# A change to a kernel

A Trainium2 kernel in Tile for eight cores. Each change is traced through the code before it is run; then its result is given, and at the end why.

## The inputs

From the reference program:

~~~python
D_MODEL = 1024
BATCH = 1
SEQ = 512
DEPTH = 2
GRID_W = 64
CTX_LEN = 256
N_DIFF_HEADS = 6
DIFF_HEAD_DIM = 64
DIFF_V_DIM = 2 * DIFF_HEAD_DIM
N_FOURIER_GROUPS = 4
FOURIER_GROUP_DIM = 64
ATTN_QK_W = N_DIFF_HEADS * 2 * DIFF_HEAD_DIM
ATTN_V_W = N_DIFF_HEADS * DIFF_V_DIM
FOURIER_W = N_FOURIER_GROUPS * FOURIER_GROUP_DIM
EVEN_IN_W = 2 * ATTN_QK_W + ATTN_V_W + FOURIER_W
EVEN_MIX_W = ATTN_V_W + FOURIER_W
CONV_K = 3
N_EXPERTS = 16
EC_CAPACITY_FACTOR = 2
D_EXPERT = 1024
ROPE_BASE = 10000.0
Q_BLOCK = 128
EPS = 1e-6
N_EVEN = (DEPTH + 1) // 2
N_ODD = DEPTH // 2
kernel_name = 'hybrid_diffattn_fourier_shortconv_ecmoe_dit'
_drawn_inputs = setup_float32
def setup_float32(seed: int = 0) -> dict:
    key = jax.random.key(0)
    ks = jax.random.split(key, 24)
    def nrm(k, shape, s):
        return jax.random.normal(k, shape, jnp.float32) * s
    D = D_MODEL
    return {
        'x': nrm(ks[0], (BATCH, SEQ, D), 1.0),
        'c': nrm(ks[1], (BATCH, D), 1.0),
        'ctx': nrm(ks[2], (BATCH, CTX_LEN, D), 1.0),
        'c_ctx': nrm(ks[3], (D,), 1.0),
        'ada_w': nrm(ks[4], (DEPTH, D, 6 * D), 0.5 * D ** -0.5),
        'ada_b': nrm(ks[5], (DEPTH, 6 * D), 0.02),
        'norm_mix': 1.0 + nrm(ks[6], (DEPTH, D), 0.02),
        'norm_ffn': 1.0 + nrm(ks[7], (DEPTH, D), 0.02),
        'attn_w_in': nrm(ks[8], (N_EVEN, D, EVEN_IN_W), D ** -0.5),
        'attn_q_norm': 1.0 + nrm(ks[9], (N_EVEN, DIFF_HEAD_DIM), 0.02),
        'attn_k_norm': 1.0 + nrm(ks[10], (N_EVEN, DIFF_HEAD_DIM), 0.02),
        'lam_q1': nrm(ks[11], (N_EVEN, DIFF_HEAD_DIM), 0.1),
        'lam_k1': nrm(ks[12], (N_EVEN, DIFF_HEAD_DIM), 0.1),
        'lam_q2': nrm(ks[13], (N_EVEN, DIFF_HEAD_DIM), 0.1),
        'lam_k2': nrm(ks[14], (N_EVEN, DIFF_HEAD_DIM), 0.1),
        'attn_subln': 1.0 + nrm(ks[15], (N_EVEN, DIFF_V_DIM), 0.02),
        'attn_w_out': nrm(ks[16], (N_EVEN, EVEN_MIX_W, D), EVEN_MIX_W ** -0.5),
        'conv_w_in': nrm(ks[17], (N_ODD, D, 3 * D), D ** -0.5),
        'conv_w': nrm(ks[18], (N_ODD, CONV_K, D), CONV_K ** -0.5),
        'conv_w_out': nrm(ks[19], (N_ODD, D, D), D ** -0.5),
        'router_w': nrm(ks[20], (DEPTH, D, N_EXPERTS), D ** -0.5),
        'moe_w_gate': nrm(ks[21], (DEPTH, N_EXPERTS, D, D_EXPERT), D ** -0.5),
        'moe_w_up': nrm(ks[22], (DEPTH, N_EXPERTS, D, D_EXPERT), D ** -0.5),
        'moe_w_down': nrm(ks[23], (DEPTH, N_EXPERTS, D_EXPERT, D), D_EXPERT ** -0.5),
    }
def setup_float32(seed=0):
    import zlib
    import numpy as np
    out = dict(_drawn_inputs(seed))
    spreads = {}
    factors = {'norm_mix': 4.19,
     'norm_ffn': 6.275,
     'attn_q_norm': 8.0,
     'attn_k_norm': 8.0,
     'lam_k1': 6.627,
     'lam_q2': 7.221,
     'lam_k2': 8.0,
     'attn_subln': 8.0}
    for name, (base, spread) in spreads.items():
        noise = np.random.default_rng([zlib.crc32(name.encode()), seed]).standard_normal(out[name].shape)
        drawn = base * np.exp(spread * noise) if base else spread * noise
        out[name] = __import__('jax').numpy.asarray(drawn.astype(out[name].dtype))
    for name, factor in factors.items():
        out[name] = (out[name] * factor).astype(out[name].dtype)
    return out
def setup_inputs():
    return {k: jnp.asarray(v).astype(jnp.bfloat16) for k, v in setup_float32(0).items()}
~~~

## The kernel

This version passes the check below. Parts that the changes do not touch are left out, as marked.

~~~python
import numpy as np
from concourse import mybir
import concourse.bass as bass
F = mybir.dt
ACT = mybir.ActivationFunctionType
ALU = mybir.AluOpType
AX = mybir.AxisListType
GROUPS = [list(range(8))]
EPS = 1e-6
def input_shard_spec():
    a = ("core_a", "core_b", "hbm")
    return {
        "moe_w_gate": (None, a, None, None),
        "moe_w_up": (None, a, None, None),
        "moe_w_down": (None, a, None, None),
        "ada_w": (None, None, a),
        "ada_b": (None, a),
        "conv_w": (None, None, a),
    }
def _tables():
    p = np.arange(128)
    block = (p[:, None] // 64 == p[None, :] // 64).astype(np.float32)
# ... lines 23 to 39 left out
    dft = np.concatenate([np.cos(ang), np.sin(ang)], 1).astype(np.float16)
    dft = dft.reshape(4, 128, 1024).transpose(1, 0, 2)
# ... lines 42 to 53 left out
def kernel(tc, ins, outs):
# ... lines 55 to 62 left out
    V, S, P, T, Q = nc.vector, nc.scalar, nc.gpsimd, nc.tensor, nc.sync
    pid = nc.partition_id()
    es = contextlib.ExitStack()
    with es:
# ... lines 67 to 69 left out
        def big(shape, dt, name):
            return ps.tile(shape, dt, name=name, tag="big", bufs=3)
        last = {}
        def chained(q, inst):
            prev = last.get(q)
            if prev is not None:
                tc.add_manual_dep(inst.ins, prev, mybir.DependencyInfo(mybir.DependencyClass.NoSync, mybir.DependencyReason.DATA))
            last[q] = inst.ins.name
            return inst
        def ld(out, in_):
            return chained("q", Q.dma_start(out=out, in_=in_))
        def sml(shape, dt, name):
            return ps.tile(shape, dt, name=name, tag="sml", bufs=2)
        def busy(n, get=big):
            w = get([128, 512], F.float32, "busy")
            for _ in range(n):
                chained("pe", T.matmul(w[:], lhsT=ones_h[:], rhs=ones_h[:, 0:1].to_broadcast([128, 512]), start=True, stop=True, skip_group_check=True))
        def exchange(jobs, shared):
            with tc.collective(replica_groups=GROUPS, shared_outs=[s[:] for s in shared], sems=len(jobs)) as cc:
                for sem, (o, i, kw, acq) in zip(cc.sems, jobs):
                    inc = cc.remote_dma_broadcast_einops(o, i, remote_sem=sem, **kw)
                    cc.wait_inc(sem, inc, acquire=[acq])
        def col(ap, shape):
            return ap.unsqueeze(2).to_broadcast(shape)
        c32 = cp.tile([128, NC32], F.float32, name="c32")
        rows = cp.tile([32, 128], F.bfloat16, name="rows")
        rows2 = cp.tile([32, 128], F.bfloat16, name="rows2")
        ident_b = cp.tile([128, 128], F.bfloat16, name="ident_b")
        ident_h = cp.tile([128, 128], F.float16, name="ident_h")
        adaw = cp.tile([128, 8, 768], F.bfloat16, name="adaw", tag="adaw")
        adab = cp.tile([1, 2, 768], F.bfloat16, name="adab")
# ... lines 101 to 103 left out
        for n in range(4):
            ld(adaw[:, 2 * n:2 * n + 2], asrc[:, 2 * n:2 * n + 2])
        chained("act0", S.dma_start(out=rows[16:32], in_=ins["norm_mix"][:].rearrange("l (k p) -> (l k) p", p=128)))
        chained("act0", S.dma_start(out=adab[:], in_=ins["ada_b"][:].unsqueeze(0)))
        S.preload_act_table_set("natural_log_exp_and_others")
        at = tc.sbuf_pool(name="attn", bufs=1)
        A = at.__enter__()
        xs = A.tile([128, 6, 1024], F.bfloat16, name="xs", tag="T1")
        xsrc = ins["x"][0].rearrange("(i p) d -> p i d", p=128)
        ld(xs[:, 0:2], xsrc[:, 0:2])
        win = cp.tile([128, 8, 384], F.bfloat16, name="win", tag="T3")
        wf = A.tile([128, 8, 64], F.bfloat16, name="wf")
        t64 = A.tile([64, 64], F.float16, name="t64")
        xo = cp.tile([64, 1024], F.bfloat16, name="xo", tag="x2a")
        lamv = cp.tile([1, 4, 64], F.bfloat16, name="lamv")
# ... lines 119 to 125 left out
        epsc = cp.tile([128, 1], F.float32, name="epsc")
        V.memset(epsc[:], EPS)
        idf = A.tile([128, 128], F.float32, name="idf", tag="nhi")
        ident_ = cp.tile([128, 128], F.float32, name="ident")
        ident = ident_[:]
        P.iota(idf[:], pattern=[[1, 128]], base=0, channel_multiplier=-1, allow_small_or_imprecise_dtypes=True)
        V.tensor_scalar(ident_b[:], idf[:], 0.0, None, op0=ALU.is_equal)
        V.tensor_scalar(ident_h[:], idf[:], 0.0, None, op0=ALU.is_equal)
        V.tensor_scalar(ident, idf[:], 0.0, None, op0=ALU.is_equal)
        mean_b = cp.tile([128, 128], F.bfloat16, name="mean_b")
        V.memset(mean_b[:], 1.0 / 1024)
        ones_h = cp.tile([128, 128], F.float16, name="ones_h")
        V.memset(ones_h[:], 1.0)
        onesr = cp.tile([1, 128], F.float32, name="onesr")
        V.memset(onesr[:], 1.0)
        epsw = cp.tile([4, 128], F.bfloat16, name="epsw")
        V.memset(epsw[:], 64 * EPS / 3)
        prm_ps = sml([128, 64], F.bfloat16, "prm_ps")
        T.transpose(prm_ps[:, 0:32], rows[:], ident_b[0:32, 0:32])
        prm = cp.tile([128, 64], F.float32, name="prm")
# ... lines 146 to 149 left out
        sl = cp.tile([128, 16], F.float32, name="sl")
        S.activation(sl[:], cvec, ACT.Exp, scale=-1.0)
        V.tensor_scalar_add(sl[:], sl[:], 1.0)
        V.reciprocal(sl[:], sl[:])
        V.tensor_mul(sl[:], sl[:], cvec)
        cv = cp.tile([128, 4, 8], F.bfloat16, name="cv")
# ... lines 156 to 158 left out
        bsel = cp.tile([1, 4], F.bfloat16, name="bsel")
        V.memset(bsel[:], 0.0)
        V.memset(bsel[:, 0:1], 1.0)
        V.memset(bsel[:, 2:3], 1.0)
        def ada_mm(l, wt, nv, mm):
            ad = sml([128, 6, 2 * nv], F.float32, "ad")
            for k in range(8):
                for j in range(6):
                    mm(ad[:, j], lhsT=wt[:, k, j * 128:(j + 1) * 128], rhs=cv[:, 0:2 * nv, k], start=(k == 0 and j == 0), stop=False, skip_group_check=True)
            for j in range(6):
                mm(ad[:, j], lhsT=adab[0:1, l, j * 128:(j + 1) * 128], rhs=bsel[:, 0:2 * nv], start=False, stop=True, skip_group_check=True)
            adl = cp.tile([128, 6, nv], F.float32, name=f"adl{l}")
            V.tensor_reduce(adl[:], ad[:].rearrange("p j (v h) -> p j v h", h=2), op=ALU.add, axis=AX.X)
            return adl
        def ada_ex(l, adl, nv):
            al = cp.tile([128, 8, 6, nv], F.float32, name=f"adall{l}")
            exchange([(al[:], adl[:], dict(repeat="R p j v -> S p R j v"), al[:])], [al])
            return al[:].rearrange("p R j v -> p (R j) v")
        adl0 = ada_mm(0, adaw, 2, T.matmul)
        ad0 = ada_ex(0, adl0, 2)
        wsrc = ins["attn_w_in"][0].rearrange("(k p) f -> p k f", p=128)
        V.tensor_copy(xs[0:1, 2, 0:1], adl0[0:1, 0, 0:1])
        def ld_win(n):
            ld(win[:, :, n * 128:(n + 1) * 128], wsrc[:, :, bass.ds(pid * 128 + n * 768, 128)])
# ... lines 183 to 198 left out
        dft = cp.tile([128, 4, 1024], F.float16, name="dft", tag="adaw")
        ld(dft[:], dft_d[:])
        s1 = wp.tile([128, 4096], F.float32, name="s1", tag="moe_w_down0", bufs=1)
        s2 = wp.tile([128, 4096], F.float32, name="s2", tag="moe_w_up1", bufs=1)
        s3 = wp.tile([128, 4096], F.float32, name="s3", tag="moe_w_gate1", bufs=1)
        wts = {}
        WN = ("moe_w_gate", "moe_w_up", "moe_w_down")
        def load_moe(l, j, nm, qs, pool, gate_src=None, eng=None):
            if qs[0] == 0:
                wts[l, nm, j] = pool.tile([128, 8, 1024], F.bfloat16, name=f"w{nm}{l}{j}", tag=f"{nm}{j}", bufs=1)
            w = wts[l, nm, j]
            src = ins[nm][l, j].rearrange("(k p) f -> p k f", p=128)
            if gate_src is not None:
                if eng is None:
                    P.tensor_copy(w[0:1, 2 * qs[0], 0:1], gate_src)
                else:
                    chained("dve", V.tensor_copy(w[0:1, 2 * qs[0], 0:1], gate_src))
            for q in qs:
                ld(w[:, 2 * q:2 * q + 2], src[:, 2 * q:2 * q + 2])
        load_moe(0, 0, WN[0], range(4), wp)
        load_moe(0, 0, WN[1], range(4), wp)
        wo = cp.tile([128, 8, 1024], F.bfloat16, name="wo", tag="wo")
        ld(wo[:, 0:6], ins["attn_w_out"][0, 0:768].rearrange("(k p) f -> p k f", p=128))
        ld(wo[:, 6:8], ins["attn_w_out"][0, 768:1024].rearrange("(p u) f -> p u f", u=2))
        wrt = cp.tile([128, 2, 8, 16], F.bfloat16, name="wrt")
        ld(wrt[:], ins["router_w"][:].rearrange("l (k p) e -> p l k e", p=128))
        def chunk(a, c, v=0):
            return a[:, c * 8:(c + 1) * 8, v]
        def pe(*a_, **k_):
            return chained("pe", T.matmul(*a_, **k_))
        def act(*a_, **k_):
            return chained("act", S.activation(*a_, **k_))
        def affine(src, l, c_sh, v, nm, which, mul=1.0):
            a = cp.tile([128, 8], F.float32, name=nm)
            V.tensor_scalar(a[:], chunk(src, c_sh + 1, v), 1.0, mul, op0=ALU.add, op1=ALU.mult)
            V.tensor_mul(a[:], a[:], which[:, l * 8:(l + 1) * 8])
            return a
        ssq = A.tile([128, 6], F.float32, name="ssq")
        rsx = A.tile([128, 6], F.float32, name="rsx")
        nrx = A.tile([128, 6], F.float32, name="nrx")
        junk = s3[:, 1536:2560]
        xT = cp.tile([128, 8, 768], F.bfloat16, name="xT", tag="T2")
        nrow4 = A.tile([4, 768], F.bfloat16, name="nrow4")
        n2row = A.tile([4, 768], F.bfloat16, name="n2row")
        sh4 = A.tile([128, 2, 8, 4], F.bfloat16, name="sh4")
        whi = A.tile([128, 8, 384], F.bfloat16, name="whi", tag="T4")
        wlo = A.tile([128, 8, 384], F.bfloat16, name="wlo", tag="T5")
        wvx = A.tile([128, 8, 192], F.float16, name="wvx")
        wvc = A.tile([128, 8, 128], F.float16, name="wvc")
        t1_ = s2[:, 0:2560].rearrange("p (a b) -> p a b", a=2)
        qk, sq = t1_[:, 0], t1_[:, 1]
        srow4 = A.tile([4, 832], F.bfloat16, name="srow4")
        shi = A.tile([4, 832], F.bfloat16, name="shi")
        rkf = s3[:, 0:1536].rearrange("p (a b) -> p a b", a=2)
        rk, kf = rkf[:, 0], rkf[:, 1]
        rt = s1[:, 2048:3584].rearrange("p (a b) -> p a b", a=3)
        khl = A.tile([128, 2, 768], F.float16, name="khl", tag="khl")
        qhl = A.tile([128, 2, 512], F.bfloat16, name="qhl")
        wtmp = [s1[:, 1024 * n:1024 * n + 1024].rearrange("p (a b) -> p a b", a=8) for n in range(2)]
        rq = A.tile([128, 4, 2], F.float32, name="rq")
        nrq = A.tile([128, 4, 2], F.float32, name="nrq")
# ... lines 260 to 262 left out
        v16 = A.tile([128, 6, 128], F.float16, name="v16")
        z16 = A.tile([128, 4, 64], F.float16, name="z16")
        kp = big([128, 1024], F.float32, "kp")
        swp = big([128, 1024], F.float32, "swp")
        qs = big([128, 1024], F.float32, "qs")
        qp, ssk = qs[:, 0:512], qs[:, 512:1024]
        def xt(i):
            tp = sml([128, 8, 128], F.bfloat16, "tp")
            for k in range(8):
                chained("pe", T.transpose(tp[:, k], xs[:, i, k * 128:(k + 1) * 128], ident_b[:]))
            chained("dve", V.tensor_copy(xT[:, :, i * 128:(i + 1) * 128], tp[:]))
        def square(i):
            act(junk, xs[:, i], ACT.Square, accum_out=ssq[:, i:i + 1])
        def norms(a, b):
            act(ssq[:, a:b], ssq[:, a:b], ACT.Ln, scale=1.0 / 1024, bias=epsc[:])
            act(nrx[:, a:b], ssq[:, a:b], ACT.Exp, scale=0.5)
        nr4 = A.tile([128, 6, 4], F.bfloat16, name="nr4")
        def norm_rows(a, b):
            chained("dve", V.tensor_scalar(nr4[:, a:b], col(nrx[:, a:b], [128, b - a, 4]), -1.0, None, op0=ALU.mult))
            chained("dve", V.scalar_tensor_tensor(nr4[:, a:b, 3], nrx[:, a:b], -1.0, nr4[:, a:b, 0], op0=ALU.mult, op1=ALU.subtract))
            nps = sml([4, (b - a) * 128], F.float32, "nps")
            for i in range(a, b):
                pe(nps[:, (i - a) * 128:(i - a + 1) * 128], lhsT=nr4[:, i], rhs=ident_b[:], start=True, stop=True)
            return nps
        def norm_out(nps, a, b):
            n = slice(a * 128, b * 128)
            chained("dve", V.tensor_copy(nrow4[:, n], nps[:]))
        def norm_sq(nps, a, b):
            act(n2row[:, a * 128:b * 128], nps[:], ACT.Square)
        def wmul(eng, q, tmp, src, a):
            for h in range(2):
                k = slice(4 * h, 4 * h + 4)
                chained(q, eng.tensor_tensor(tmp[:, k], src[:, k], col(a[:, k], [128, 4, 128]), op=ALU.mult))
        def whi_(tmp, c, h):
            k = slice(4 * h, 4 * h + 4)
            chained("act", S.copy(whi[:, k, c:c + 128], tmp[:, k]))
        def wlo_(eng, q, tmp, c):
            for h in range(2):
                k = slice(4 * h, 4 * h + 4)
                chained(q, eng.tensor_tensor(wlo[:, k, c:c + 128], tmp[:, k], whi[:, k, c:c + 128], op=ALU.subtract))
        def proj(dst, w, n0, n, wc, first):
            for k in range(8):
                pe(dst, lhsT=w[:, k, wc:wc + 128], rhs=xT[:, k, n0:n0 + n], start=(first and k == 0), stop=False)
        def shift(dst, n0, n, s0):
            pe(dst, lhsT=srow4[:, s0:s0 + 128], rhs=nrow4[:, n0:n0 + n], start=False, stop=True)
        def srows(v, o, w0, w1):
            for k in range(8):
                pe(swp[0:4, o:o + w1 - w0], lhsT=sh4[:, v, k], rhs=win[:, k, w0:w1], start=(k == 0), stop=(k == 7))
        def srows_out(a, b, src):
            chained("act", S.copy(shi[:, a:b], src))
            chained("dve", V.scalar_tensor_tensor(srow4[:, a:b], shi[:, a:b], msks, src, op0=ALU.mult, op1=ALU.subtract))
        def sums(dst, a, n):
            pe(dst, lhsT=block, rhs=sq[:, a:a + n], start=True, stop=False)
            pe(dst, lhsT=epsw[:], rhs=n2row[:, a:a + n], start=False, stop=True)
        def rinv(dst, src, scale):
            act(dst, src, ACT.Ln, scale=scale)
            act(dst, dst, ACT.Exp, scale=-0.5)
        def dve(i_):
            return chained("dve", i_)
        def pool(i_):
            return chained("pool", i_)
# ... lines 324 to 342 left out
        wlo_(V, "dve", wtmp[0], 0)
        proj(kp[:, 0:512], whi, 0, 512, 0, True)
        nps0 = norm_rows(0, 4)
        srows(0, 128, 128, 256)
        norm_out(nps0, 0, 4)
        square(4)
        wmul(V, "dve", wtmp[0], win[:, :, 0:128], ax)
        srows_out(128, 256, swp[0:4, 128:256])
        norm_sq(nps0, 0, 4)
        proj(kp[:, 0:512], wlo, 0, 512, 0, False)
        shift(kp[:, 0:512], 0, 512, 128)
        pool(P.tensor_tensor(cosT, col(cr, [128, 8, 64]), cc_.unsqueeze(1).to_broadcast([128, 8, 64]), op=ALU.add))
        pool(P.tensor_tensor(sinT, col(sr, [128, 8, 64]), sc_.unsqueeze(1).to_broadcast([128, 8, 64]), op=ALU.add))
        prm_p2 = sml([128, 32], F.bfloat16, "prm_p2")
        chained("pe", T.transpose(prm_p2[:], rows2[:], ident_b[0:32, 0:32]))
        dve(V.tensor_copy(prm[:, 32:54], prm_p2[:, 0:22]))
        lm = cp.tile([1, 2, 64], F.float32, name="lm")
        ls = cp.tile([1, 2], F.float32, name="ls")
        subl8 = cp.tile([128, 1], F.float32, name="subl8")
        neglam = cp.tile([128, 1], F.float32, name="neglam")
        dve(V.tensor_scalar(subl8[:], subl, 0.8, None, op0=ALU.mult))
        dve(V.tensor_mul(lm[:], lamv[:, 0:2], lamv[:, 2:4]))
        dve(V.tensor_reduce(ls[:], lm[:], op=ALU.add, axis=AX.X))
        whi_(wtmp[1], 256, 0)
        whi_(wtmp[1], 256, 1)
# ... lines 368 to 372 left out
        wlo_(V, "dve", wtmp[0], 128)
        chained("act", S.mul(qk[:, 0:512], kp[:, 0:512], gk))
        act(ls[:], ls[:], ACT.Exp)
        proj(qp, whi, 0, 512, 128, True)
        sums(ssk, 0, 512)
        rinv(rk[:, 0:512], ssk, 1.0 / 64)
        srows(0, 0, 0, 128)
        srows(1, 512, 128, 256)
        def rope(a, dst, tmp):
            pool(P.tensor_mul(dst, qk[:, a:a + 512], cosf))
            dve(V.stream_shuffle(tmp, qk[:, a:a + 512], shuf))
            dve(V.tensor_mul(tmp, tmp, sinf))
            return lambda: dve(V.tensor_add(dst, dst, tmp))
        add_k = rope(0, kf[:, 0:512], rt[:, 0])
        wlo_(V, "dve", wtmp[1], 256)
        dve(V.tensor_sub(ls[:, 0:1], ls[:, 1:2], ls[:, 0:1]))
        dve(V.tensor_scalar_add(ls[:, 0:1], ls[:, 0:1], -0.2))
        srows_out(0, 128, swp[0:4, 0:128])
        srows_out(512, 640, swp[0:4, 512:640])
        square(5)
        norms(4, 6)
        proj(qp, wlo, 0, 512, 128, False)
        shift(qp, 0, 512, 0)
        nps1 = norm_rows(4, 6)
        pool(P.tensor_tensor(wvx[:, :, 0:128], win[:, :, 256:384], col(ax[:], [128, 8, 128]), op=ALU.mult))
        pool(P.tensor_tensor(wvx[:, :, 128:192], wf[:], col(ax[:], [128, 8, 64]), op=ALU.mult))
        pool(P.tensor_tensor(wvc[:], win[:, :, 256:384], col(ac[:], [128, 8, 128]), op=ALU.mult))
        add_k()
        dve(V.tensor_mul(kf[:, 0:512], kf[:, 0:512], rk[:, 0:512]))
        chained("act", S.copy(khl[:, 0, 0:512], kf[:, 0:512]))
        chained("act", S.mul(qk[:, 768:1280], qp, gq))
        norm_out(nps1, 4, 6)
        norm_sq(nps1, 4, 6)
        qf = rt[:, 2]
        add_q = rope(768, qf, rt[:, 1])
        act(sq[:, 768:1280], qp, ACT.Square)
        proj(kp[:, 512:768], whi, 512, 256, 256, True)
        proj(kp[:, 512:768], wlo, 512, 256, 256, False)
        shift(kp[:, 512:768], 512, 256, 512)
        srows(0, 256, 256, 384)
        srows(1, 640, 256, 384)
        pe(swp[:, 1023:1024], lhsT=onesr[:], rhs=ls[:, 0:1], start=True, stop=True)
        for k in range(8):
            pe(swp[0:4, 768:832], lhsT=sh4[:, 0, k], rhs=wf[:, k], start=(k == 0), stop=(k == 7))
        act(sq[:, 512:768], kp[:, 512:768], ACT.Square)
        chained("act", S.mul(qk[:, 512:768], kp[:, 512:768], gk))
        skc = ssk
        ssq_ps = skc[:, 256:264].rearrange("p (a b) -> p a b", a=4)
        sums(skc[:, 0:256], 512, 256)
        for i in range(4):
            pe(ssq_ps[:, i], lhsT=sq[:, 768 + i * 128:768 + (i + 1) * 128], rhs=sel2, start=True, stop=False)
            pe(ssq_ps[:, i], lhsT=n2row[:, i * 128:(i + 1) * 128], rhs=epsw[:, 0:2], start=False, stop=True)
        act(rsx[:], ssq[:], ACT.Exp, scale=-0.5)
        srows_out(256, 384, swp[0:4, 256:384])
        srows_out(640, 768, swp[0:4, 640:768])
        srows_out(384, 448, swp[0:4, 768:832])
        dve(V.tensor_copy(neglam[:], swp[:, 1023:1024]))
        dve(V.tensor_sub(khl[:, 1, 0:512], kf[:, 0:512], khl[:, 0, 0:512]))
        add_q()
        chained("act", S.copy(qhl[:, 0], qf))
        rinv(rk[:, 512:768], skc[:, 0:256], 1.0 / 64)
        dve(V.tensor_sub(qhl[:, 1], qf, qhl[:, 0]))
        dve(V.tensor_mul(kf[:, 512:768], qk[:, 512:768], rk[:, 512:768]))
        chained("act", S.copy(khl[:, 0, 512:768], kf[:, 512:768]))
        dve(V.tensor_sub(khl[:, 1, 512:768], kf[:, 512:768], khl[:, 0, 512:768]))
        rinv(rq[:], ssq_ps, 1.0)
        dve(V.tensor_scalar(nrq[:], rq[:], -1.0, None, op0=ALU.mult))
        vps = {}
        f16 = A.tile([128, 4, 64], F.float16, name="f16")
        fT = A.tile([64, 512], F.float16, name="fT")
        def v_proj(h):
            vp = sml([128, 2, 192], F.float32, "vp")
            w, s0, n = (wvx, 256, 192) if h < 2 else (wvc, 640, 128)
            for j in range(2):
                i = 2 * h + j
                for k in range(8):
                    pe(vp[:, j, 0:n], lhsT=xT[:, k, i * 128:(i + 1) * 128], rhs=w[:, k, 0:n], start=(k == 0), stop=False)
                pe(vp[:, j, 0:n], lhsT=nrow4[:, i * 128:(i + 1) * 128], rhs=srow4[:, s0:s0 + n], start=False, stop=True)
            vps[h] = vp
        def v_evac(h):
            for j in range(2):
                i = 2 * h + j
                chained("act", S.mul(v16[:, i], vps[h][:, j, 0:128], rsx[:, i:i + 1]))
                if h < 2:
                    chained("act", S.mul(f16[:, i], vps[h][:, j, 128:192], rsx[:, i:i + 1]))
        def z_mid():
            ftp = sml([64, 512], F.float16, "ftp")
            for i in range(4):
                chained("pe", T.transpose(ftp[:, i * 128:(i + 1) * 128], f16[:, i], ident_h[:]))
            dve(V.tensor_copy(fT[:], ftp[:]))
        def z_out():
            zp = sml([128, 4, 64], F.float32, "zp")
            for i in range(4):
                pe(zp[:, i], lhsT=fT[:, i * 128:(i + 1) * 128], rhs=t64[:], start=True, stop=True)
            dve(V.tensor_copy(z16[:], zp[:]))
        v_proj(0)
        v_evac(0)
        load_moe(0, 1, WN[0], range(4), wp)
        adaw1 = cp.tile([128, 8, 768], F.bfloat16, name="adaw1", tag="T2")
        asrc1 = ins["ada_w"][1].rearrange("(k p) f -> p k f", p=128)
        for n in range(2):
            ld(adaw1[:, 4 * n:4 * n + 4], asrc1[:, 4 * n:4 * n + 4])
        load_moe(0, 1, WN[1], range(4), wp)
        wc = cp.tile([128, 8, 384], F.bfloat16, name="wc", tag="T3")
# ... lines 477 to 479 left out
        tb = cp.tile([128, 4, 512], F.bfloat16, name="tb")
        ld(tb[:], tb_d[:])
        oT = cp.tile([128, 512], F.float16, name="oT")
        yF = cp.tile([32, 512], F.float16, name="yF")
        t2_ = A.tile([128, 8, 768], F.float16, name="t2_", tag="T1")
        eall = t2_[:, 0:4]
        sps, sms, dgs, apss, oos, orrs = {}, {}, {}, {}, {}, {}
        a2v = [eall[:, j] for j in range(4)]
        def aTv(i):
            return t2_[:, 4 + i % 2].rearrange("p (k q) -> p k q", k=6)
        def pe_scores(*tiles):
            for im in tiles:
                sps[im] = big([128, 1024], F.float32, "sp")
            for o, n in ((0, 512), (512, 256)):
                for x, (qi, ki) in enumerate(((0, 0), (1, 0), (0, 1))):
                    for i, m in tiles:
                        r = slice(m * 64, (m + 1) * 64)
                        chained("pe", T.matmul(sps[i, m][:, o:o + n], lhsT=qhl[r, qi, i * 128:(i + 1) * 128], rhs=khl[r, ki, o:o + n], start=(x == 0), stop=(x == 2)))
        def dve_max(i, m):
            if m == 0:
                sms[i, "nb"] = A.tile([128, 2], F.float32, name="nb", tag="nb", bufs=2)
                sms[i, "sm"] = A.tile([128, 2], F.float32, name="sm", tag="sm", bufs=2)
            nb = sms[i, "nb"]
            chained("dve", V.reduce_max(nb[:, m:m + 1], sps[i, m][:, 0:768], axis=AX.X))
            chained("dve", V.tensor_scalar(nb[:, m:m + 1], nb[:, m:m + 1], nrq[:, i, m:m + 1], None, op0=ALU.mult))
        def act_exp(i, m):
            chained("act", S.activation(a2v[(2 * i + m) % 4], sps[i, m][:, 0:768], ACT.Exp, scale=rq[:, i, m:m + 1],
                                        bias=sms[i, "nb"][:, m:m + 1], accum_out=sms[i, "sm"][:, m:m + 1]))
        def dve_dg(i):
            sm = sms[i, "sm"]
            chained("dve", V.reciprocal(sm[:], sm[:]))
            for m in range(2):
                d0 = (2 * i + m) % 4 * 128
                dgs[i, m] = t2_[:, 6, d0:d0 + 128]
                if m == 0:
                    chained("dve", V.tensor_scalar(dgs[i, m], ident_h[:], sm[:, 0:1], None, op0=ALU.mult))
                else:
                    chained("dve", V.tensor_scalar(dgs[i, m], ident_h[:], sm[:, 1:2], neglam[:], op0=ALU.mult, op1=ALU.mult))
        def pe_probs(i):
            for h in range(2):
                aps = apss[i, h] = sml([128, 3, 128], F.float32, "aps")
                for kt in range(3):
                    for m in range(2):
                        kt_ = h * 3 + kt
                        kk = kt_ * 128
                        chained("pe", T.matmul(aps[:, kt], lhsT=a2v[(2 * i + m) % 4][:, kk:kk + 128], rhs=dgs[i, m], start=(m == 0), stop=(m == 1)))
        def act_cp(i):
            chained("act", S.copy(aTv(i)[:, 0:3], apss[i, 0][:]))
        def dve_cp(i):
            chained("dve", V.tensor_copy(aTv(i)[:, 3:6], apss[i, 1][:]))
        def pe_pv(i):
            home = sps[i + 2, 1] if i < 2 else big([128, 1024], F.float32, "oo")
            oos[i] = home[:, 768:1024].rearrange("p (a q) -> p a q", a=2)
            for kt in range(6):
                chained("pe", T.matmul(oos[i][:, 0], lhsT=v16[:, kt], rhs=aTv(i)[:, kt], start=(kt == 0), stop=(kt == 5)))
        def act_sq(i):
            osq = orrs[i, "q"] = A.tile([128, 128], F.float16, name="osq", tag="osq", bufs=2)
            chained("act", S.activation(osq[:], oos[i][:, 0], ACT.Square, scale=0.125))
        def pe_ss(i):
            chained("pe", T.matmul(oos[i][:, 1], lhsT=ones_h[:], rhs=orrs[i, "q"][:], start=True, stop=True))
        def act_rs(i):
            orr = orrs[i] = A.tile([128, 128], F.float32, name="orr", tag="orr", bufs=2)
            chained("act", S.activation(orr[:], oos[i][:, 1], ACT.Ln, scale=64.0 / 128, bias=epsc[:]))
            chained("act", S.activation(orr[:], orr[:], ACT.Exp, scale=-0.5))
        def dve_o(i):
            chained("dve", V.scalar_tensor_tensor(oT[:, i * 128:(i + 1) * 128], oos[i][:, 0], subl8[:], orrs[i][:], op0=ALU.mult, op1=ALU.mult))
        def fourier():
            fps = sml([32, 512], F.float32, "fps")
            for i in range(4):
                for h in range(2):
                    chained("pe", T.matmul(fps[:], lhsT=z16[:, i, h * 32:(h + 1) * 32], rhs=dft[:, i, h * 512:(h + 1) * 512], start=(i == 0 and h == 0), stop=(i == 3 and h == 1)))
            chained("act", S.mul(yF[:], fps[:], float(1.0 / np.sqrt(512.0 * 64.0))))
        late = {}
        def ada1_start():
            late["ad1"] = ada_ex(1, ada_mm(1, adaw1, 1, pe), 1)
        pe_scores((0, 0), (0, 1))
        pe_scores((1, 0))
        dve_max(0, 0)
        act_exp(0, 0)
        dve_max(0, 1)
        v_proj(1)
        pe_scores((1, 1))
        v_proj(2)
        act_exp(0, 1)
        v_evac(1)
# ... lines 565 to 567 left out
        for i in range(4):
# ... lines 569 to 571 left out
            if i > 0:
                act_rs(i - 1)
            pe_probs(i)
            if i < 3:
                dve_max(i + 1, 1)
            if i < 2:
                pe_scores((i + 2, 0))
# ... lines 579 to 589 left out
            if i == 0:
                z_out()
            if i == 1:
                ada1_start()
            if i == 2:
                fourier()
            pe_ss(i)
        act_rs(3)
        dve_o(3)
        at.__exit__(None, None, None)
        B = es.enter_context(tc.sbuf_pool(name="late", bufs=1))
        oTr = cp.tile([128, 8, 64], F.float16, name="oTr")
        yFr = cp.tile([128, 2, 64], F.float16, name="yFr")
        exchange([
            (oTr[:], oT[:], dict(rearrange="R p (S t) -> S p R t"), oTr[:]),
            (yFr[:], yF[:], dict(rearrange="R (p u) (S t) -> S (R p) u t", sizes=dict(u=2)), yFr[:]),
        ], [oTr, yFr])
        wr32 = cp.tile([128, 2, 8, 16], F.float32, name="wr32")
        def affine_c(src, l, c_sh, nm, which):
            a_ = cp.tile([128, 8], F.float32, name=nm)
            dve(V.tensor_scalar(a_[:], chunk(src, c_sh + 1), 1.0, None, op0=ALU.add))
            dve(V.tensor_mul(a_[:], a_[:], which[:, l * 8:(l + 1) * 8]))
            return a_
        def router_prep(l, ad, nm):
            af = affine_c(ad, l, 3, "af" + nm, nffn)
            aw = cp.tile([128, 8, 16], F.float32, name="aw" + nm, tag="aw")
            dve(V.tensor_mul(aw[:], wr32[:, l], col(af[:], [128, 8, 16])))
            awp = cp.tile([128, 8, 32], F.float16, name="awp" + nm)
            dve(V.tensor_copy(awp[:, :, 0:16], aw[:]))
            dve(V.tensor_sub(awp[:, :, 16:32], aw[:], awp[:, :, 0:16]))
            sp = sml([64, 16], F.float32, "shr")
            for m in range(8):
                pe(sp[:], lhsT=chunk(ad, 3)[:, m:m + 1].to_broadcast([128, 64]), rhs=wr32[:, l, m], start=(m == 0), stop=(m == 7))
            sb = cp.tile([64, 16], F.float32, name="shrb" + nm)
            dve(V.tensor_copy(sb[:], sp[:]))
            return af, awp, sb
        def own_prep():
            late["xoT"] = xoT = cp.tile([128, 8, 64], F.float32, name="xoT")
            tp = sml([128, 8, 64], F.bfloat16, "tpo")
            for k in range(8):
                chained("pe", T.transpose(tp[:, k], xo[:, k * 128:(k + 1) * 128], ident_b[0:64, 0:64]))
            chained("act", S.copy(xoT[:], tp[:]))
            dve(V.tensor_copy(wr32[:], wrt[:]))
            late["rp0"] = router_prep(0, ad0, "a")
        def prep1_scale():
            am1 = affine_c(late["ad1"], 1, 0, "am1", nmix)
            wcs = cp.tile([128, 8, 384], F.float16, name="wcs", tag="T2")
            for n in range(3):
                q = slice(n * 128, n * 128 + 128)
                pool(P.tensor_tensor(wcs[:, :, q], wc[:, :, q], col(am1[:], [128, 8, 128]), op=ALU.mult))
            dcw = cp.tile([128, 3, 128], F.bfloat16, name="dcw")
            for n in range(3):
                pool(P.tensor_scalar(dcw[:, n], ident_b[:], cw[:, n:n + 1], None, op0=ALU.mult))
            ad1 = late["ad1"]
            sh2 = cp.tile([128, 8, 2], F.bfloat16, name="sh2")
            dve(V.tensor_copy(sh2[:, :, 0], chunk(ad1, 0)))
            dve(V.tensor_sub(sh2[:, :, 1], chunk(ad1, 0), sh2[:, :, 0]))
            gm64 = cp.tile([128, 8], F.float32, name="gm64")
            dve(V.tensor_scalar_mul(gm64[:], chunk(ad1, 2), 64.0))
            s64 = cp.tile([128, 1], F.float32, name="s64")
            dve(V.memset(s64[:], 1.0 / 64))
            late.update(wcs=wcs, gm64=gm64, s64=s64, dcw=dcw, sh2=sh2)
        def prep1_bias():
            late["rp1"] = router_prep(1, late["ad1"], "b")
            bp = sml([128, 3, 2], F.float32, "bp")
            for n in range(3):
                for k in range(8):
                    pe(bp[:, n], lhsT=wc[:, k, n * 128:(n + 1) * 128], rhs=late["sh2"][:, k], start=(k == 0), stop=(k == 7))
            cb = cp.tile([128, 3], F.float32, name="cb")
            dve(V.tensor_reduce(cb[:], bp[:], op=ALU.add, axis=AX.X))
            cb64 = cp.tile([128, 1], F.float32, name="cb64")
            dve(V.tensor_scalar_mul(cb64[:], cb[:, 1:2], 1.0 / 64))
            late.update(cb=cb, cb64=cb64)
        busy(6)
        own_prep()
        B3 = [128, 8, 64]
        load_moe(0, 0, WN[2], range(4), wp, oTr[0:1, 0, 0:1], V)
        def out_proj(w, rhs_k, gcol, xin, nm, order):
            x1 = cp.tile(B3, F.float32, name="x1" + nm)
            for h in range(2):
                yp = sml([128, 4, 64], F.float32, "yp" + nm)
                for mm in range(4):
                    m = 4 * h + mm
                    for n, k in enumerate(order):
                        chained("pe", T.matmul(yp[:, mm], lhsT=w[:, k, m * 128:(m + 1) * 128], rhs=rhs_k(k), start=(n == 0), stop=(n == 7)))
                for mm in range(4):
                    m = 4 * h + mm
                    chained("dve", V.scalar_tensor_tensor(x1[:, m], yp[:, mm], gcol[:, m:m + 1], xin[:, m], op0=ALU.mult, op1=ALU.add))
            return x1
        def moe(l, x1, rp, sh, gcol, nm, hooks):
            af, aw, shrb = rp
            sqs = B.tile(B3, F.bfloat16, name="nsq", tag="nsq", bufs=1)
            xh = B.tile(B3, F.float16, name="xh", tag="rec0", bufs=1)
            xl = B.tile(B3, F.float16, name="xl", tag="rec1", bufs=1)
# ... lines 684 to 700 left out
            r64 = B.tile([64, 1], F.float32, name="r64", tag="r64", bufs=1)
            chained("act", S.activation(r64[:], ms, ACT.Ln, bias=epsc[0:64]))
            chained("act", S.activation(r64[:], r64[:], ACT.Exp, scale=-0.5))
            lgs = B.tile([64, 16], F.float32, name="lgs", tag="lgs", bufs=1)
            chained("dve", V.scalar_tensor_tensor(lgs[:], lg[:, 0:16], r64[:], shrb[:], op0=ALU.mult, op1=ALU.add))
            chained("dve", V.scalar_tensor_tensor(lgs[:], lg[:, 16:32], r64[:], lgs[:], op0=ALU.mult, op1=ALU.add))
            mx = B.tile([64, 1], F.float32, name="mx", tag="mx", bufs=1)
            chained("dve", V.tensor_reduce(mx[:], lgs[:], op=ALU.max, axis=AX.X, negate=True))
            aff = B.tile([64, 16], F.float32, name="aff", tag="aff", bufs=1)
            asum = B.tile([64, 1], F.float32, name="asum", tag="asum", bufs=1)
            hm = B.tile([64, 1024], F.float16, name="hm", tag="hm", bufs=1)
# ... lines 712 to 717 left out
            acol = B.tile([128, 4, 2], F.float32, name="acol", tag="acol", bufs=1)
            hall = B.tile([128, 4, 1024], F.float16, name="hall", tag="X1", bufs=1)
# ... lines 720 to 731 left out
            rank = B.tile([128, 4, 2], F.float32, name="rank", tag="rank", bufs=1)
            cj = B.tile([128, 512], F.bfloat16, name="cj", tag="cj", bufs=1)
            sel = B.tile([128, 4, 2, 64], F.float16, name="sel", tag="sel", bufs=1)
            selg = B.tile([128, 4, 2, 64], F.float16, name="selg", tag="selg", bufs=1)
            xgs = [big([128, 4, 128], F.float32, "xg") for n in range(2)]
            nacol = B.tile([128, 4], F.float32, name="nacol", tag="nacol", bufs=1)
            chained("dve", V.tensor_scalar(nacol[:], acol[:, :, 1], -1.0, None, op0=ALU.mult))
            def dve_rank(i, j):
                chained("dve", V.scalar_tensor_tensor(cj[:], ars[j][:].rearrange("p a q -> p (a q)"), acol[:, i, j:j + 1], tb[:, i],
                                                      op0=ALU.subtract, op1=ALU.is_gt, accum_out=rank[:, i, j:j + 1]))
            def pool_rank(i, j):
                n = i - 2
                chained("act", S.activation(diff[:, n], ars[j][:].rearrange("p a q -> p (a q)"), ACT.Identity, bias=nacol[:, i:i + 1]))
                chained("pool", P.tensor_tensor(diff[:, n], diff[:, n], tb[:, i], op=ALU.subtract))
            def act_rank(i, j):
                n = i - 2
                chained("act", S.activation(cnt[:, n], diff[:, n], ACT.Sign, accum_out=rank2[:, i, j:j + 1]))
            def choose(i):
                for j in range(2):
                    r_ = rank2 if (i, j) in ((2, 1), (3, 1)) else rank
                    chained("dve", V.tensor_scalar(sel[:, i, j], iota, r_[:, i, j:j + 1], None, op0=ALU.is_equal))
                for m in range(8):
                    chained("pe", T.matmul(xgs[m // 4][:, m % 4], lhsT=hall[:, i, m * 128:(m + 1) * 128], rhs=sel[:, i].rearrange("p j s -> p (j s)"),
                                           start=(i == 0 and m % 4 == 0), stop=(i == 3), skip_group_check=True))
            diff = B.tile([128, 2, 512], F.float32, name="diff", tag="rec0", bufs=1)
            cnt = B.tile([128, 2, 512], F.bfloat16, name="cnt", tag="rec1", bufs=1)
            rank2 = B.tile([128, 4, 2], F.float32, name="rank2", tag="rank2", bufs=1)
# ... lines 759 to 776 left out
            xg16 = B.tile([128, 8, 128], F.float16, name="xg16", tag="xg16", bufs=1)
# ... lines 778 to 781 left out
            act = B.tile([128, 2, 8, 64], F.float16, name="act", tag="act", bufs=1)
            for j in range(2):
# ... lines 784 to 796 left out
                th = B.tile([128, 8, 64], F.float32, name="th", tag="th", bufs=1)
# ... lines 798 to 801 left out
                if j == 0:
# ... lines 803 to 805 left out
                    sgT = B.tile([128, 128, 4], F.float16, name="sgT", tag="sgT", bufs=1)
# ... lines 807 to 809 left out
            y16 = B.tile([128, 1024], F.float16, name="y16", tag="y16", bufs=1)
            x2 = cp.tile(B3, F.float32 if l == 0 else F.bfloat16, name="x2" + nm, tag="x2" + nm)
# ... lines 812 to 820 left out
            part = B.tile([128, 2, 8, 4, 64], F.float16, name="part", tag="X1", bufs=1)
            rec = [B.tile([128, 8, 4, 64], F.float16, name="rec", tag=f"rec{n}", bufs=1) for n in range(2)]
# ... lines 823 to 846 left out
        def half0(n, x2):
            if n == 0:
                late["h1"] = B.tile(B3, F.float16, name="h1")
                late["nsq"] = B.tile(B3, F.bfloat16, name="nsq", tag="nsq", bufs=1)
            q = slice(4 * n, 4 * n + 4)
            chained("act", S.copy(late["h1"][:, q], x2[:, q]))
            act(late["nsq"][:, q], x2[:, q], ACT.Square)
            if n == 1:
                late["nss"] = sml([128, 64], F.float32, "nss")
                for m in range(8):
                    pe(late["nss"][:], lhsT=mean_b[:], rhs=late["nsq"][:, m], start=(m == 0), stop=(m == 7))
        def after_gather0(xg16):
            prep1_scale()
        def after_ex0(hall):
            load_moe(0, 1, WN[2], range(4), B, hall[0:1, 0, 0:1], V)
            wo1 = cp.tile([128, 8, 1024], F.bfloat16, name="wo1", tag="wo")
            late["wo1"] = wo1
            for n in range(4):
                ld(wo1[:, 2 * n:2 * n + 2], ins["conv_w_out"][0].rearrange("(k p) f -> p k f", p=128)[:, 2 * n:2 * n + 2])
        def after_ffn0():
            load_moe(1, 0, WN[0], range(4), wp)
            load_moe(1, 0, WN[1], range(2), wp)
        def after_recv0(rc):
            load_moe(1, 0, WN[1], range(2, 3), wp, rc[0:1, 0, 0, 0:1])
        x2 = moe(0, x1, late["rp0"], chunk(ad0, 3), chunk(ad0, 5), "a", dict(ex=after_ex0, gather=after_gather0, ffn0=after_ffn0, recv=after_recv0, half=half0, wait=prep1_bias))
        ad1 = late["ad1"]
        r1 = B.tile([128, 64], F.float32, name="r1")
# ... lines 874 to 876 left out
        h1T_ = B.tile([128, 2, 8, 4, 64], F.float16, name="h1T", tag="X1", bufs=1)
        h1T = [h1T_[:, n] for n in range(2)]
        rall = B.tile([128, 8, 64], F.float32, name="rall", tag="hm", bufs=1)
# ... lines 880 to 886 left out
        for nn, n, ks in ((0, 1, (0, 1, 2, 3)), (1, 2, (0, 1, 2, 3)), (0, 1, (4, 5, 6, 7)), (1, 2, (4, 5, 6, 7)), (2, 0, range(8))):
# ... lines 888 to 890 left out
        z = B.tile([128, 514], F.float16, name="z", tag="z")
# ... lines 892 to 894 left out
        za = B.tile([128, 512], F.float32, name="za", tag="rec0", bufs=1)
        zb = B.tile([128, 512], F.float32, name="zb", tag="rec1", bufs=1)
        zc = B.tile([128, 512], F.float32, name="zc", tag="th", bufs=1)
        bg = B.tile([128, 512], F.float32, name="bg", tag="y16", bufs=1)
# ... lines 899 to 906 left out
        u16 = B.tile([128, 512], F.float16, name="u16")
        chained("dve", V.scalar_tensor_tensor(u16[:], bg[:], cb[:, 0:1], conv[:], op0=ALU.add, op1=ALU.mult))
        busy(8)
        ur = B.tile([128, 8, 64], F.float16, name="ur")
# ... lines 911 to 914 left out
        def after_gather1(xg16):
            pass
        def after_ex1(hall):
            load_moe(1, 1, WN[1], range(3, 4), wp, hall[0:1, 0, 0:1], V)
            load_moe(1, 0, WN[2], range(2), wp)
            load_moe(1, 1, WN[2], range(2), B)
            load_moe(1, 0, WN[2], range(2, 4), wp)
            load_moe(1, 1, WN[2], range(2, 4), B)
        nop = lambda *a: None
        om = B.tile([64, 1024], F.bfloat16, name="om", tag="hm", bufs=1)
        def out_half(n, x4):
            tp = sml([64, 512], F.bfloat16, "otp")
            for m in range(4):
                chained("pe", T.transpose(tp[:, m * 128:(m + 1) * 128], x4[:, 4 * n + m], ident_b[:]))
            chained("act", S.copy(om[:, 512 * n:512 * n + 512], tp[:]))
        moe(1, x3, late["rp1"], chunk(ad1, 3), chunk(ad1, 5), "b", dict(ex=after_ex1, gather=after_gather1, ffn0=nop, recv=nop, half=out_half, wait=lambda: busy(5)))
        oalls = [B.tile([128, 4, 512], F.bfloat16, name="oall", tag=f"rec{n}", bufs=1) for n in range(2)]
        odst = outs[0][0].rearrange("(p i) f -> p i f", i=4)
# ... lines 933 to 936 left out
~~~

## The check

Each version is built for the chip and then run in the instruction-level simulator with its race detector on. The run must end, and the outputs must be finite and agree with the reference within bounds. A version can fail by a data race, a semaphore race, a deadlock, NaN or inf, wrong values, a read of memory that it has not written, or a refusal by the build. The simulator fills memory that was never written with NaN and refuses most reads of bytes that still belong to an earlier tile. Tile gives a tile its slot at its first write; tiles of one tag take their slots in the order in which the code first writes them, while other ready work may be reordered; a deadlock over slots is found when the kernel is built. The race detector takes semaphore waits and drains, with what follows from them, as order. Queue order serves between TensorE's matmuls and transposes, except in the row-tile case below; on another engine it does not order a compute instruction's write after an earlier compute instruction's read, whatever the distance. It also counts as data races, when nothing orders them, two engines on one PSUM bank and 32-partition quadrant, reads included; two matmuls from different row tiles of one tiling mode into one bank and quadrant; and two Pool instructions in which different Q7 cores both read or both write the same 16 partitions, the cores being counted from each operand's start partition. A wait on an engine's compute instruction covers its earlier compute instructions. Most reads of SBUF or PSUM bytes last written under another tensor's name are refused, padding included.

## Change 1, to the kernel above

~~~diff
--- before.py
+++ after.py
@@ -160,21 +160,23 @@
         V.memset(bsel[:], 0.0)
         V.memset(bsel[:, 0:1], 1.0)
         V.memset(bsel[:, 2:3], 1.0)
-        def ada_mm(l, wt, nv, mm):
-            ad = sml([128, 6, 2 * nv], F.float32, "ad")
-            for k in range(8):
+        def ada_k(ad, l, wt, nv, mm, ks):
+            for k in ks:
                 for j in range(6):
                     mm(ad[:, j], lhsT=wt[:, k, j * 128:(j + 1) * 128], rhs=cv[:, 0:2 * nv, k], start=(k == 0 and j == 0), stop=False, skip_group_check=True)
-            for j in range(6):
-                mm(ad[:, j], lhsT=adab[0:1, l, j * 128:(j + 1) * 128], rhs=bsel[:, 0:2 * nv], start=False, stop=True, skip_group_check=True)
+            if ks[-1] == 7:
+                for j in range(6):
+                    mm(ad[:, j], lhsT=adab[0:1, l, j * 128:(j + 1) * 128], rhs=bsel[:, 0:2 * nv], start=False, stop=True, skip_group_check=True)
+        def ada_sum(ad, l, nv):
             adl = cp.tile([128, 6, nv], F.float32, name=f"adl{l}")
-            V.tensor_reduce(adl[:], ad[:].rearrange("p j (v h) -> p j v h", h=2), op=ALU.add, axis=AX.X)
-            return adl
+            return adl, V.tensor_reduce(adl[:], ad.rearrange("p j (v h) -> p j v h", h=2), op=ALU.add, axis=AX.X)
         def ada_ex(l, adl, nv):
             al = cp.tile([128, 8, 6, nv], F.float32, name=f"adall{l}")
             exchange([(al[:], adl[:], dict(repeat="R p j v -> S p R j v"), al[:])], [al])
             return al[:].rearrange("p R j v -> p (R j) v")
-        adl0 = ada_mm(0, adaw, 2, T.matmul)
+        adps = sml([128, 6, 4], F.float32, "ad")
+        ada_k(adps[:], 0, adaw, 2, T.matmul, range(8))
+        adl0, _ = ada_sum(adps[:], 0, 2)
         ad0 = ada_ex(0, adl0, 2)
         wsrc = ins["attn_w_in"][0].rearrange("(k p) f -> p k f", p=128)
         V.tensor_copy(xs[0:1, 2, 0:1], adl0[0:1, 0, 0:1])
@@ -411,44 +413,46 @@
         shift(kp[:, 512:768], 512, 256, 512)
         srows(0, 256, 256, 384)
         srows(1, 640, 256, 384)
+        vps = {}
+        f16 = A.tile([128, 4, 64], F.float16, name="f16")
+        fT = A.tile([64, 512], F.float16, name="fT")
+        def v_proj(h, js=(0, 1)):
+            w, s0, n = (wvx, 256, 192) if h < 2 else (wvc, 640, 128)
+            if js[0] == 0:
+                vps[h] = sml([128, 2, 192], F.float32, "vp")
+            vp = vps[h]
+            for j in js:
+                i = 2 * h + j
+                for k in range(8):
+                    pe(vp[:, j, 0:n], lhsT=xT[:, k, i * 128:(i + 1) * 128], rhs=w[:, k, 0:n], start=(k == 0), stop=False)
+                pe(vp[:, j, 0:n], lhsT=nrow4[:, i * 128:(i + 1) * 128], rhs=srow4[:, s0:s0 + n], start=False, stop=True)
         pe(swp[:, 1023:1024], lhsT=onesr[:], rhs=ls[:, 0:1], start=True, stop=True)
         for k in range(8):
             pe(swp[0:4, 768:832], lhsT=sh4[:, 0, k], rhs=wf[:, k], start=(k == 0), stop=(k == 7))
         act(sq[:, 512:768], kp[:, 512:768], ACT.Square)
         chained("act", S.mul(qk[:, 512:768], kp[:, 512:768], gk))
+        act(rsx[:], ssq[:], ACT.Exp, scale=-0.5)
+        srows_out(256, 384, swp[0:4, 256:384])
+        srows_out(384, 448, swp[0:4, 768:832])
         skc = ssk
         ssq_ps = skc[:, 256:264].rearrange("p (a b) -> p a b", a=4)
         sums(skc[:, 0:256], 512, 256)
+        v_proj(0, (0,))
         for i in range(4):
             pe(ssq_ps[:, i], lhsT=sq[:, 768 + i * 128:768 + (i + 1) * 128], rhs=sel2, start=True, stop=False)
             pe(ssq_ps[:, i], lhsT=n2row[:, i * 128:(i + 1) * 128], rhs=epsw[:, 0:2], start=False, stop=True)
-        act(rsx[:], ssq[:], ACT.Exp, scale=-0.5)
-        srows_out(256, 384, swp[0:4, 256:384])
-        srows_out(640, 768, swp[0:4, 640:768])
-        srows_out(384, 448, swp[0:4, 768:832])
-        dve(V.tensor_copy(neglam[:], swp[:, 1023:1024]))
-        dve(V.tensor_sub(khl[:, 1, 0:512], kf[:, 0:512], khl[:, 0, 0:512]))
         add_q()
         chained("act", S.copy(qhl[:, 0], qf))
         rinv(rk[:, 512:768], skc[:, 0:256], 1.0 / 64)
+        dve(V.tensor_sub(khl[:, 1, 0:512], kf[:, 0:512], khl[:, 0, 0:512]))
         dve(V.tensor_sub(qhl[:, 1], qf, qhl[:, 0]))
         dve(V.tensor_mul(kf[:, 512:768], qk[:, 512:768], rk[:, 512:768]))
         chained("act", S.copy(khl[:, 0, 512:768], kf[:, 512:768]))
         dve(V.tensor_sub(khl[:, 1, 512:768], kf[:, 512:768], khl[:, 0, 512:768]))
         rinv(rq[:], ssq_ps, 1.0)
         dve(V.tensor_scalar(nrq[:], rq[:], -1.0, None, op0=ALU.mult))
-        vps = {}
-        f16 = A.tile([128, 4, 64], F.float16, name="f16")
-        fT = A.tile([64, 512], F.float16, name="fT")
-        def v_proj(h):
-            vp = sml([128, 2, 192], F.float32, "vp")
-            w, s0, n = (wvx, 256, 192) if h < 2 else (wvc, 640, 128)
-            for j in range(2):
-                i = 2 * h + j
-                for k in range(8):
-                    pe(vp[:, j, 0:n], lhsT=xT[:, k, i * 128:(i + 1) * 128], rhs=w[:, k, 0:n], start=(k == 0), stop=False)
-                pe(vp[:, j, 0:n], lhsT=nrow4[:, i * 128:(i + 1) * 128], rhs=srow4[:, s0:s0 + n], start=False, stop=True)
-            vps[h] = vp
+        srows_out(640, 768, swp[0:4, 640:768])
+        dve(V.tensor_copy(neglam[:], swp[:, 1023:1024]))
         def v_evac(h):
             for j in range(2):
                 i = 2 * h + j
@@ -465,7 +469,7 @@
             for i in range(4):
                 pe(zp[:, i], lhsT=fT[:, i * 128:(i + 1) * 128], rhs=t64[:], start=True, stop=True)
             dve(V.tensor_copy(z16[:], zp[:]))
-        v_proj(0)
+        v_proj(0, (1,))
         v_evac(0)
         load_moe(0, 1, WN[0], range(4), wp)
         adaw1 = cp.tile([128, 8, 768], F.bfloat16, name="adaw1", tag="T2")
@@ -528,7 +532,7 @@
         def dve_cp(i):
             chained("dve", V.tensor_copy(aTv(i)[:, 3:6], apss[i, 1][:]))
         def pe_pv(i):
-            home = sps[i + 2, 1] if i < 2 else big([128, 1024], F.float32, "oo")
+            home = sps[i + 2, 1] if i < 2 else homes[i]
             oos[i] = home[:, 768:1024].rearrange("p (a q) -> p a q", a=2)
             for kt in range(6):
                 chained("pe", T.matmul(oos[i][:, 0], lhsT=v16[:, kt], rhs=aTv(i)[:, kt], start=(kt == 0), stop=(kt == 5)))
@@ -543,15 +547,18 @@
             chained("act", S.activation(orr[:], orr[:], ACT.Exp, scale=-0.5))
         def dve_o(i):
             chained("dve", V.scalar_tensor_tensor(oT[:, i * 128:(i + 1) * 128], oos[i][:, 0], subl8[:], orrs[i][:], op0=ALU.mult, op1=ALU.mult))
-        def fourier():
-            fps = sml([32, 512], F.float32, "fps")
-            for i in range(4):
-                for h in range(2):
-                    chained("pe", T.matmul(fps[:], lhsT=z16[:, i, h * 32:(h + 1) * 32], rhs=dft[:, i, h * 512:(h + 1) * 512], start=(i == 0 and h == 0), stop=(i == 3 and h == 1)))
-            chained("act", S.mul(yF[:], fps[:], float(1.0 / np.sqrt(512.0 * 64.0))))
+        homes = {}
+        def new_home(i):
+            homes[i] = big([128, 1024], F.float32, "oo")
+        def fourier(js):
+            for j in js:
+                i, h = j // 2, j % 2
+                chained("pe", T.matmul(homes[2][0:32, 0:512], lhsT=z16[:, i, h * 32:(h + 1) * 32], rhs=dft[:, i, h * 512:(h + 1) * 512], start=(j == 0), stop=(j == 7)))
+        def fourier_out():
+            chained("act", S.mul(yF[:], homes[2][0:32, 0:512], float(1.0 / np.sqrt(512.0 * 64.0))))
         late = {}
-        def ada1_start():
-            late["ad1"] = ada_ex(1, ada_mm(1, adaw1, 1, pe), 1)
+        def ada1(ks):
+            ada_k(homes[3][:, 0:12].rearrange("p (j v) -> p j v", j=6), 1, adaw1, 1, pe, ks)
         pe_scores((0, 0), (0, 1))
         pe_scores((1, 0))
         dve_max(0, 0)
@@ -572,6 +579,12 @@
             if i > 0:
                 act_rs(i - 1)
             pe_probs(i)
+            if i == 3:
+                new_home(3)
+            if i == 2:
+                fourier(range(3, 8))
+            if i == 3:
+                ada1(range(4))
             if i < 3:
                 dve_max(i + 1, 1)
             if i < 2:
@@ -590,12 +603,17 @@
             if i == 0:
                 z_out()
             if i == 1:
-                ada1_start()
+                new_home(2)
+                fourier(range(3))
             if i == 2:
-                fourier()
+                fourier_out()
+            if i == 3:
+                ada1(range(4, 8))
             pe_ss(i)
         act_rs(3)
         dve_o(3)
+        adl1, adsum = ada_sum(homes[3][:, 0:12].rearrange("p (j v) -> p j v", j=6), 1, 1)
+        dve(adsum)
         at.__exit__(None, None, None)
         B = es.enter_context(tc.sbuf_pool(name="late", bufs=1))
         oTr = cp.tile([128, 8, 64], F.float16, name="oTr")
@@ -604,6 +622,7 @@
             (oTr[:], oT[:], dict(rearrange="R p (S t) -> S p R t"), oTr[:]),
             (yFr[:], yF[:], dict(rearrange="R (p u) (S t) -> S (R p) u t", sizes=dict(u=2)), yFr[:]),
         ], [oTr, yFr])
+        late["ad1"] = ada_ex(1, adl1, 1)
         wr32 = cp.tile([128, 2, 8, 16], F.float32, name="wr32")
         def affine_c(src, l, c_sh, nm, which):
             a_ = cp.tile([128, 8], F.float32, name=nm)
~~~

### Trace

1. Hunks in order.
 - H1: `ada_mm` splits into `ada_k` (a range of k into a caller's PSUM view) and `ada_sum`. Layer 0 keeps an `sml` tile.
 - H2: `v_proj` moves up and takes `js`. `v_proj(0, (0,))` runs between the `sums` and `ssq_ps` matmuls. `rsx`, three `srows_out` calls, `neglam` and one `khl` subtraction move.
 - H3: `v_proj(0)` becomes `v_proj(0, (1,))`.
 - H4: `pe_pv` takes its home for i=2,3 from `homes`.
 - H5: `fourier` writes `homes[2][0:32, 0:512]` and is split 3/5. `ada1` writes `homes[3][:, 0:12]`, split 4/4. Both tiles have tag `big`, bufs=3.
 - H6, H7: call sites in the i loop, then `ada_sum` on DVE before the `attn` pool closes.
 - H8: `ada_ex(1, ...)` moves after the oT/yF exchange.

2. Does the split accumulation in `ada_k` still sum correctly? `start=(k == 0 and j == 0)`.
 - Layer 0, `range(8)`: k=0, j=0 clears the bank's bits. The five other j columns find clear bits and overwrite. k=1..7 add, and `ks[-1] == 7` adds the bias. This is the old sequence.
 - Layer 1: `range(4)` has `ks[-1]` 3, so no bias and no reset at the end. `range(4, 8)` begins at k=4 with start False and adds, k=7 adds, then come the bias matmuls.
 - Width: 6 x 2 = 12 columns, with rhs `cv[:, 0:2, k]`, so `(p, 6, 2)` matches.
 - The sum survives if nothing starts a group in that bank between the halves; step 6 takes that up.

3. `ada_sum` rearranges `ad` directly. Both callers pass APs (`adps[:]` and a rearranged slice). The output `adl` is [128,6,nv] and h=2 is reduced. For nv=1, (6,2) gives (6,1,2), reduced to (6,1). DVE takes one PSUM input here, which is legal. `dve(adsum)` attaches the chain edge right after the instruction is created.

4. H2: are the operands of `v_proj(0, (0,))` written before it in code? It uses s0=256, n=192, hence `srow4[:, 256:448]`.
 - Writers: `srows_out(256, 384, ...)` and `srows_out(384, 448, swp[0:4, 768:832])`, both now above it. Their sources are `srows(0, 256, 256, 384)` and the wf loop into `swp[0:4, 768:832]`, both above them.
 - `nrow4[:, 0:128]` comes from `norm_out(nps0, 0, 4)`. `wvx` comes from the Pool products above. xT tile 0 was already used by `proj`.
 - `srow4[:, 640:768]` is needed only by `v_proj(2)`, which stays after the moved `srows_out(640, 768, ...)`.
 - `rsx` reads `ssq` after `norms(4, 6)`, which is earlier on the ACT chain. No later printed line rewrites `ssq` before that read.

5. Can the new order cycle? PE waits for `srow4` from DVE. That DVE work sits behind the layer's earlier rope and `kf` products, and needs ACT's `shi` copies and PE's `swp` rows, all issued earlier. `rinv(rk[:, 512:768], ...)` needs PE's sums and, by bank, possibly the `ssq_ps` matmuls, which now follow `v_proj(0, (0,))`. The `v_proj` inputs do not wait for that `rinv`. `nrq` and `neglam` come after on DVE, and no wait runs backwards.
 - The `vp` tile takes an `sml` slot with `nps1` already read by `norm_out` and `norm_sq`. No other `sml` tile is first written between j=0 and j=1. The j=1 start clears bits in the shared bank (2 x 192 fp32 = 1536 B), but only bits; j=0 is finished and its data stays, as the Trainium skill states for PSUM.
 - `khl[:, 1, 0:512]` reads `kf[:, 0:512]`, which the later `kf` write (512:768) does not touch.
 - The moved `neglam` copy is the last read of `swp`. `swp`'s slot goes to score tile (1,0), so that matmul waits for it. The copy depends on `rinv(rq)`, not on scores.

6. H5: banks. A [128,1024] fp32 tile is 4096 B per partition, two banks: columns 0..511 and 512..1023. `fourier` uses columns 0..511 on partitions 0..31. `oos[2]` uses columns 768..1023, the second bank. `ada1` uses columns 0..11 and `oos[3]` the second bank. So `pe_pv` and `pe_ss` starts cannot clear the bits of the open Fourier or ada group. ACT's `fourier_out` and DVE's `adsum` read the first bank while PE may write the second: no shared bank.
 - Fourier: j=0 starts; j=0,1,2 run at i=1, and j=3..7 at i=2 with stop at j=7. For j=2, i=1 and h=0; for j=7, i=3 and h=1. That is the old set of eight pairs. `z16` is written by `z_out` at i=0.

7. Slots of `big` over the loop, in first-write order: (0,0) A, (0,1) B, (1,0) C, (1,1) A, (2,0) B, (2,1) C, (3,0) A, (3,1) B, oo2 C, oo3 A. Does the earlier oo2 (end of i=1 rather than inside i=2) deadlock?
 - C is held by (2,1), which also houses `oos[0]`. Its releases are `act_exp(2, 1)` and the last read of `oos[0]`, `dve_o(0)`. These calls are in left-out lines.
 - `act_rs(0)` is printed at i=1 before `pe_probs(1)`, and it needs only `pe_ss(0)`, earlier on PE. `dve_o(0)` needs that. `act_exp(2, 1)` needs `dve_max(2, 1)`, printed at i=1, and must precede `pe_probs(2)`.
 - PE's `fourier(range(3))` stands in front of `pe_ss(1)`. `pe_ss(1)` feeds `act_rs(1)` at i=2, printed after the left-out lines where `act_exp(2, 1)` can at latest stand. So neither release waits for `pe_ss(1)`; no printed line closes a loop.
 - oo3 at i=3 needs (3,0)'s exp. `pe_probs(3)`, just before, already reads that result. No loop.

8. `adaw1` (tag T2) is now read until i=3. The next T2 tile, `wcs`, is first written in `prep1_scale`, which needs `late["ad1"]` and so follows those reads. `adl1` is written before its exchange sends it.

9. H8: `late["ad1"]` is set before `prep1_scale`, `prep1_bias` and `ad1 = late["ad1"]` run. Every core runs the same exchange order: layer 0, oT/yF, ada 1. Each of these three exchanges has its own `sems` and shared outputs. `adl1` is in `cp`, so closing the `attn` pool does not free it. The first exchange does not wait for the second.

10. `pe_pv` finds `homes[2]` (set at i=1) and `homes[3]` (set right after `pe_probs(3)`). `pe_pv(i)` must follow `pe_probs(i)` and precede `pe_ss(i)`. No read covers unwritten columns of either home: the reads are 0:32 x 0:512, 0:12 and the two `oos` halves.

11. Weighing: no fault follows from the printed lines. The riskiest new access is the split Fourier group in a tile shared with `oos[2]`. `oos[i] = home[:, 768:1024]` closes it, since that lies in the other bank. What remains open is a slot wait through the left-out loop lines. The forecast is that the version will pass.

Verdict before the run: it passes the check (chance of passing: 86 in 100).

### Result

The version passed the check.

## Why change 1 passed

A near version read memory that it had not written, or went out of bounds:

~~~text
concourse.bass_interp.WorkerFailure: Worker process crashed during simulation: 1 (exit code 1), 2 (exit code 1), 3 (exit code 1), 4 (exit code 1), 5 (exit code 1), 6 (exit code 1), 7 (exit code 1), 8 (exit code 1)
Worker 1 raised RuntimeError: Attempt to read data for sbuf tensor srow4_284 (id: 51) accessed memory that's uninitialized
(The other workers' errors are in this exception's `raised`, and on stderr.)
~~~

From that version to this one:

~~~diff
--- before.py
+++ after.py
@@ -432,4 +432,7 @@
         act(sq[:, 512:768], kp[:, 512:768], ACT.Square)
         chained("act", S.mul(qk[:, 512:768], kp[:, 512:768], gk))
+        act(rsx[:], ssq[:], ACT.Exp, scale=-0.5)
+        srows_out(256, 384, swp[0:4, 256:384])
+        srows_out(384, 448, swp[0:4, 768:832])
         skc = ssk
         ssq_ps = skc[:, 256:264].rearrange("p (a b) -> p a b", a=4)
@@ -439,7 +442,4 @@
             pe(ssq_ps[:, i], lhsT=sq[:, 768 + i * 128:768 + (i + 1) * 128], rhs=sel2, start=True, stop=False)
             pe(ssq_ps[:, i], lhsT=n2row[:, i * 128:(i + 1) * 128], rhs=epsw[:, 0:2], start=False, stop=True)
-        act(rsx[:], ssq[:], ACT.Exp, scale=-0.5)
-        srows_out(256, 384, swp[0:4, 256:384])
-        srows_out(384, 448, swp[0:4, 768:832])
         add_q()
         chained("act", S.copy(qhl[:, 0], qf))
~~~

The place where it could most easily have broken is the hoisted half projection `v_proj(0, (0,))`. Its last matmul reads `srow4[:, s0:s0 + n]` with s0 = 256 and n = 192, hence columns 256 to 447. Those bytes have two writers: `srows_out(256, 384, swp[0:4, 256:384])` and `srows_out(384, 448, swp[0:4, 768:832])`. Both now stand before the call, so Tile records a read after a write and makes the matmul wait.

The near version had the same two lines after the `ssq_ps` loop, below the hoisted call. A read traced before its writer gets no dependency on it; the later write waits for the read instead, so the matmul finds these bytes unwritten. Its message, `srow4_284 ... uninitialized`, names exactly that tile. The diff only lifts these two calls, with the `rsx` activation, above the matmuls. `rsx` is not the named tile: its readers are in `v_evac`, called later in both versions.

The deciding rule is the checker's, that memory must be written before it is read, together with Tile's tracking of dependencies in traced order. In the original kernel the whole `v_proj(0)` came after all the `srows_out` calls. The third, for columns 640 to 767, may stay late because only `v_proj(2)` (h = 2) reads them.

On a chip. No chip run of this version is shown, and a pass in the simulator leaves that open.

The trace in hindsight. Step 4 decided it: it counted `srow4[:, 256:448]`, named both writers and found them above the call, which is the very point the near version broke. Step 11 weighed the risk wrongly: it called the split Fourier group the riskiest new access, while the near version broke at the hoisted read of `srow4`.

Steps 6 and 7 checked the other real risks: the shared homes use separate banks, and the slot order of `big` closes no loop. Step 7 rested in part on the left-out loop lines, where `act_exp(2, 1)` and `dve_o(0)` are called; the pass settles that the build finds no slot cycle. Step 9's remark that the first exchange does not wait for the second was an inference, and the run settles that the moved exchange completes.

To carry over. When part of a matmul group is hoisted above other work, list the exact columns of every operand it reads and check that each column's writer is traced before the new call, not only the tile's first writer.
